# A change to a kernel

A Trainium2 kernel in raw Bass. Each change is traced through the code before it is run; then its result is given, and at the end why.

## The inputs

From the reference program:

~~~python
D_MODEL = 1024
BATCH = 1
SEQ = 512
DEPTH = 2
DEC_BATCH = 8
DEC_SEQ = 16
PAST_LEN = 256
CHUNK = 64
N_EVEN = (DEPTH + 1) // 2
N_ODD = DEPTH // 2
RMS_EPS = 1e-6
LN_EPS = 1e-5
CONF_DIM = 512
CONF_WIDTH = 31
SSD_HEADS = 8
SSD_HEAD_DIM = 64
SSD_DIM = SSD_HEADS * SSD_HEAD_DIM
SSD_STATE = 128
SSD_GROUPS = 2
SSD_CONV = 4
SSD_XBC = SSD_DIM + 2 * SSD_GROUPS * SSD_STATE
SSD_CHUNK = CHUNK
EV_PROJ = 2 * CONF_DIM + SSD_DIM + SSD_XBC + SSD_HEADS
EV_MIX = CONF_DIM + SSD_DIM
SC_DIM = 512
SC_WIDTH = 3
FOX_HEADS = 8
FOX_HEAD_DIM = 64
FOX_DIM = FOX_HEADS * FOX_HEAD_DIM
Q_BLOCK = 128
OD_PROJ = 3 * SC_DIM + 3 * FOX_DIM + FOX_HEADS
OD_MIX = SC_DIM + FOX_DIM
MEM_TOKENS = 256
MEM_HEADS = 4
MEM_HEAD_DIM = 128
MEM_DIM = MEM_HEADS * MEM_HEAD_DIM
FFN_DIM = -(-8 * D_MODEL // (3 * 256)) * 256
kernel_name = 'hybrid_stream_encoder_step'
~~~

The reference program's inputs, by name, type and shape:

~~~text
x_prompt: float32 [1, 512, 1024]
x_sample: float32 [8, 16, 1024]
state_conf_conv: float32 [1, 8, 30, 512]
state_ssd_conv: float32 [1, 8, 3, 1024]
state_ssd: float32 [1, 8, 8, 64, 128]
state_sconv: float32 [1, 8, 2, 512]
cache_fox_k: float32 [1, 8, 256, 8, 64]
cache_fox_v: float32 [1, 8, 256, 8, 64]
cache_fox_logf: float32 [1, 8, 256, 8]
cache_mem_k: float32 [2, 8, 256, 4, 128]
cache_mem_v: float32 [2, 8, 256, 4, 128]
mem_prompt: float32 [1, 256, 1024]
norm_mix_g: float32 [2, 1024]
norm_cross_g: float32 [2, 1024]
norm_mem_g: float32 [2, 1024]
norm_ffn_g: float32 [2, 1024]
ev_w_in: float32 [1, 1024, 2568]
ev_w_out: float32 [1, 1024, 1024]
conf_dw_w: float32 [1, 31, 512]
conf_dw_b: float32 [1, 512]
conf_ln_g: float32 [1, 512]
conf_ln_b: float32 [1, 512]
ssd_conv_w: float32 [1, 4, 1024]
ssd_conv_b: float32 [1, 1024]
ssd_dt_bias: float32 [1, 8]
ssd_a_log: float32 [1, 8]
ssd_d: float32 [1, 8]
ssd_norm_g: float32 [1, 512]
od_w_in: float32 [1, 1024, 3080]
od_w_out: float32 [1, 1024, 1024]
sconv_w: float32 [1, 3, 512]
fox_q_norm_g: float32 [1, 64]
fox_k_norm_g: float32 [1, 64]
fox_f_bias: float32 [1, 8]
xa_wq: float32 [2, 1024, 512]
xa_wk: float32 [2, 1024, 512]
xa_wv: float32 [2, 1024, 512]
xa_wo: float32 [2, 512, 1024]
xa_q_norm_g: float32 [2, 128]
xa_k_norm_g: float32 [2, 128]
ffn_w1: float32 [2, 1024, 2816]
ffn_w3: float32 [2, 1024, 2816]
ffn_w2: float32 [2, 2816, 1024]
~~~

## The kernel

This version passes the check below. Parts that the changes do not touch are left out, as marked.

~~~python
from contextlib import ExitStack
import numpy as np
import concourse.bass as bass
from concourse import mybir
F32 = mybir.dt.float32
F32R = mybir.dt.float32r
BF16 = mybir.dt.bfloat16
ALU = mybir.AluOpType
ACT = mybir.ActivationFunctionType
AX_X = mybir.AxisListType.X
P = 128
D = 1024
KD = D // P
SEQ, REQ, STEP = 512, 8, 16
NS = REQ * STEP
T = SEQ + NS
# ... lines 17 to 22 left out
CONF, CW = 512, 31
XBC, XW = 1024, 4
SC, SW = 512, 3
NH = 8
HD = 64
MH, MT = 4, 256
CPROMPT, CREQ = CW - 1 + SEQ, CW - 1 + STEP
CONF_ROW = CPROMPT + REQ * CREQ
XPROMPT, XREQ = XW - 1 + SEQ, XW - 1 + STEP
XBC_ROW = XPROMPT + REQ * XREQ
# ... lines 33 to 38 left out
RING = 4
WCH = 2048
LAYERS = 2
# ... lines 42 to 50 left out
PAR = {}
# ... lines 52 to 65 left out
TILE0 = {k: v[0] for k, v in TILE.items() if k != "_"}
APPLIED, NORM, _a, _m = {}, [], 0, 0
# ... lines 68 to 74 left out
    APPLIED[_n] = _a
# ... lines 76 to 93 left out
CHUNKS, CHUNK, PIECE0 = [], {}, {"_": 0}
def _chunks(name, count, width, ends):
    CHUNK[name] = len(CHUNKS)
# ... lines 97 to 146 left out
def xbc_tile(j):
    return TILE0["xbc"] + j
def fv_tile(c):
    return TILE0["fva"] + c if c < NCH - 1 else TILE0["fvb"]
def z_tile(j):
    return TILE0["z" + "ab"[j // 2]] + j % 2
# ... lines 153 to 169 left out
def build(nc, dram):
    ctx = ExitStack()
    with ctx:
        def sb(name, shape):
            return ctx.enter_context(nc.sbuf_tensor(name, shape, F32))
        def sem(name):
            return ctx.enter_context(nc.semaphore(name))
        const = sb("const", [P, CONST["_"]])
        par = sb("par", [P, PAR["_"]])
        def cst(name, rows=P):
            o, n = CONST[name]
            return const[0:rows, o:o + n]
        def cstb(name, rows=P):
            return cst(name, rows).bitcast(BF16)
# ... lines 184 to 189 stand in the diff
        ring = sb("ring", [P, RING, WCH])
        work = sb("work", [P, 4, T])
        sq = work[:, 0:2, :]
        with nc.sbuf_tensor("rstd_split", [P, 2, T], F32R) as rstd_r:
            pass
        rstd = sb("rstd", [P, 2, T])
        tmp = work[:, 2:4, :]
        mkT = sb("mkT", [P, LAYERS, MH, MT])
# ... lines 198 to 208 left out
        ARENA = 24064
        with nc.sbuf_tensor("front", [P, KD * T + ARENA], F32) as front:
# ... lines 211 to 223 left out
        def overlay(name, at, *shape):
            with ExitStack() as over:
                if at:
                    over.enter_context(nc.sbuf_tensor(name + "_room", [P, at], F32))
                return over.enter_context(nc.sbuf_tensor(name, [P, *shape], F32R))
        forget = overlay("forget", END_AT, SEQ)
        run_forget = overlay("run_forget", WS_AT, REQ // 2, KPAIR)
        run_query = overlay("run_query", WS_AT + FORGET_RUNS, REQ // 2, P)
        od_rows_r = overlay("od_rows", ODD, 8 * T)
        od_w = overlay("od_weights", OD_W, 2, KD, P)
        fox_hi = overlay("fox_high", FQK_AT, 4, T)
# ... lines 235 to 240 stand in the diff
        rows7 = overlay("ffn_rows", 0, PRODUCTS, 2, 4, T // 2)
        raw7 = front[:, 0:GS_AT].rearrange("p (o s k t) -> p o s k t", o=PRODUCTS, s=2, k=4)
        raw14 = front[:, 0:GS_AT].rearrange("p (o k t) -> p o k t", o=2 * PRODUCTS, k=4)
        with nc.sbuf_tensor("front_r", [P, KD * T + ARENA], F32R) as front_r:
            def split_rows(at, *shape):
                n = int(np.prod(shape))
                return front_r[:, KD * T + at:KD * T + at + n].rearrange("p (s k t) -> p s k t", s=shape[0], k=shape[1])
        hs = ctx.enter_context(nc.sbuf_tensor("h_split", [P, 2, KD, T], F32R))
        ctx.enter_context(nc.sbuf_tensor("rows_room", [P, GS_AT - 2 * KD * T], F32R))
        gs = ctx.enter_context(nc.sbuf_tensor("g_split", [P, 2, GK, T], F32R))
        ws = ctx.enter_context(nc.sbuf_tensor("w_split", [P, 2, 2, KD * P], F32R))
# ... lines 252 to 267 left out
        xbcp = r(KD, XBC_ROW)
        scan_room = r.at
        zs = r(4, T)
        memx = arena[:, scan_room:scan_room + KD * MT].rearrange("p (k m) -> p k m", k=KD)
        acc = r(4, T)
        xbcc = r(KD, T)
        xbcc_at = r.at - KD * T
# ... lines 275 to 348 left out
        def wo_chunk(l, i):
            at = (CHUNK[f"wo{l}"] + i) % RING
            return ring[:, at, 0:1024], ring_r[:, at, 1024:2048], ring_r[:, at, 0:1024]
        od_hi = [od_rows_r[:, (4 + k) * T:(5 + k) * T] for k in range(4)] + [fox_hi[:, j, :] for j in range(4)]
        od_lo = [od_rows_r[:, k * T:(k + 1) * T] for k in range(4)] + [rstd_r[:, i, :] for i in range(2)] \
            + [fox_low[:, i, :] for i in range(2)]
        fox_lo = [rstd_r, fox_low]
        def fv_low(s):
            return ring_r[:, (CHUNK["fv"] + s) % RING, :].rearrange("p (k n) -> p k n", k=KD)
        def fv_piece(i):
# ... lines 359 to 364 stand in the diff
                       for w in (ring, ring_r))
            return src, ev_w[:, i % 2], lo
        def odout_piece(i):
            at = (CHUNK["odout"] + i // 2) % RING
            src, lo = (w[:, at, :].rearrange("p (k n) -> p k n", k=KD)[:, :, i % 2 * P:(i % 2 + 1) * P]
                       for w in (ring, ring_r))
            return src, od_w[:, i % 2], lo
# ... lines 372 to 375 left out
        FLOG_ROWS = 64 + 32 + NH
# ... lines 377 to 385 left out
        G = [ctx.enter_context(nc.psum_tensor(f"G{i}", [P, 1024], F32)) for i in range(2)]
        S = ctx.enter_context(nc.psum_tensor("S", [P, 2, 512], F32))
        Q = ctx.enter_context(nc.psum_tensor("Q", [P, 2, 512], F32))
        QF = Q[:, :, :].rearrange("p a b -> p (a b)")
        HT = T // 2
        GF = [G[i][:, 512 - HT:512 + HT] for i in range(2)]
# ... lines 392 to 408 left out
        od_rows_hi, od_rows, od_high, od_split = map(sem, ("od_rows_hi", "od_rows", "od_high", "od_split"))
        op_high, op_low, sum_ready, up_done = map(sem, ("op_high", "op_low", "sum_ready", "up_done"))
        row_norm, row_sum, row_diff, row_high, row_low = map(
            sem, ("row_norm", "row_sum", "row_diff", "row_high", "row_low"))
        a_read, b_read, copied, c11_read, c12_read, c22_ready, g_left = map(
            sem, ("a_read", "b_read", "copied", "c11_read", "c12_read", "c22_ready", "g_left"))
        g_raw, g_high, g_ready, down_done, down_read = map(
            sem, ("g_raw", "g_high", "g_ready", "down_done", "down_read"))
        ev_rows_hi, ev_used, ev_rows, ev_high, ev_split = map(
            sem, ("ev_rows_hi", "ev_used", "ev_rows", "ev_high", "ev_split"))
        mem_scaled, mem_tok, mem_key_eps = map(sem, ("mem_scaled", "mem_tok", "mem_key_eps"))
# ... lines 420 to 425 stand in the diff
        chunk_in = [sem(f"chunk_in{i}") for i in range(RING)]
        tile_done = sem("tile_done")
        read = [sem(f"read{i}") for i in range(2)]
        S_done, Q_done = sem("S_done"), sem("Q_done")
        S_read = [sem(f"S_read{i}") for i in range(2)]
# ... lines 431 to 435 left out
        applied = sem("applied")
        mk_applied, pool_self = sem("mk_applied"), sem("pool_self")
        small_ready, outs = sem("small_ready"), sem("outs")
        conv, xconv, xbc_done = sem("conv"), sem("xconv"), sem("xbc_done")
        mixed, conv_added, h_free, early_outs = map(sem, ("mixed", "conv_added", "h_free", "early_outs"))
        dt_abs, dt_log, cs_ready, de_ready = map(sem, ("dt_abs", "dt_log", "cs_ready", "de_ready"))
        state_in, gated, gn_squared, gn_added = map(sem, ("state_in", "gated", "gn_squared", "gn_added"))
        scan_x, scan_b, scan_l, scan_e, scan_y, scan_s, scan_run = map(
            sem, ("scan_x", "scan_b", "scan_l", "scan_e", "scan_y", "scan_s", "scan_run"))
        btok_ready, lm_ready, ee_ready, run_off = map(sem, ("btok_ready", "lm_ready", "ee_ready", "run_off"))
# ... lines 446 to 466 left out
        def tile_wait(eng, n):
            eng.wait_ge(tile_done, n + 1)
        def read_wait(eng, n):
            eng.wait_ge(read[n % 2], n // 2 + 1)
        def padded(buf, j, pad, prompt, req, off):
            a = buf[:, j, off:off + SEQ]
            b = buf[:, j, prompt:prompt + REQ * req].rearrange("p (r t) -> p r t", r=REQ)
            return a, b[:, :, off:off + STEP]
        def piece(name, u, s):
# ... lines 476 to 481 left out
            parts = [split_weights(name, s, part).rearrange("p (k n) -> p k n", k=KD) for part in range(2)]
# ... lines 483 to 508 left out
        def up_operand(l, f, i):
            if f < PLAIN:
                w = ring[:, CHUNK[f"up{l}", f] % RING, :].rearrange("p (k n) -> p k n", k=KD)
                hi, lo = (ws[:, i, part, :].rearrange("p (k n) -> p k n", k=KD) for part in range(2))
# ... lines 513 to 544 left out
        def runs(ap):
            return ap.rearrange("p (r t) -> p r t", r=REQ)
        @block.sync
        def _(sp):
# ... lines 549 to 551 left out
            def load(c, idx, free):
                array, _, width, _ = CHUNKS[c]
                if free is not None:
                    done, count = free
                    sp.wait_ge(done, count)
                sp.dma_start(ring[:, c % RING, 0:width], dram[array][idx].rearrange("a p n -> (a p) n"))\
                    .then_inc(chunk_in[c % RING], 16)
# ... lines 559 to 564 left out
            for k in range(0, KD, 2):
                sp.dma_start(x[:, k:k + 2, :], dram["x"][:, k:k + 2, :]).then_inc(x_in[k // 2], 16)
            load(1, slice(1, 2), None)
            sp.dma_start(const[:, EARLY:], dram["const"][:, EARLY:]).then_inc(const_in, 16)
            def short_conv_states():
                sp.wait_ge(sc_in, 16 * 4)
                for j in range(4):
                    read_wait(sp, TILE0["cgu"] + 2 * j + 1)
                    sp.dma_start(dram["o_sc_p"][:, j], cgu[:, j, SEQ:SEQ + SW - 1]).then_inc(sc_out, 16)
                    sp.dma_start(dram["o_sc_s"][:, j], cgu[:, j, SPROMPT:].rearrange(
                        "p (r t) -> p r t", r=REQ)[:, :, STEP:]).then_inc(sc_out, 16)
# ... lines 576 to 581 stand in the diff
                if j == KD - 1:
                    sp.wait_ge(last_read, 1)
                    sp.dma_start(dram["o_y"][:, j, 0:HT], x[:, j, 0:HT]).then_inc(y_out, 16)
                sp.wait_ge(down_read, LAYERS * DOWNS - KD + j + 1)
                at = HT if j == KD - 1 else 0
                sp.dma_start(dram["o_y"][:, j, at:T], x[:, j, at:T]).then_inc(y_out, 16)
            sp.wait_ge(y_out, 16 * (KD + 1))
        @block.gpsimd
        def _(pool):
# ... lines 591 to 596 left out
            pool.wait_ge(x_in[-1], 16)
            for j in range(4):
                pool.dma_start(aglu[:, j, CPROMPT:].rearrange("p (r t) -> p r t", r=REQ)[:, :, 0:CW - 1],
                               dram["conf_state"][:, j]).then_inc(pads_in, 16)
            for j in range(KD):
                pool.dma_start(xbcp[:, j, XPROMPT:].rearrange("p (r t) -> p r t", r=REQ)[:, :, 0:XW - 1],
                               dram["xbc_state"][:, j]).then_inc(pads_in, 16)
            def memory_keys(l):
                for i in range(l * MH, (l + 1) * MH):
                    key = mkT[:, l, i % MH, :]
                    pool.wait_ge(rstd_ready, i + (3 if l else 2))
                    nc.gpsimd.tensor_tensor(key, key, rstd[:, (i + (0 if l else 1)) % 2, 0:MT], ALU.mult).then_inc(pool_self, 1)
# ... lines 609 to 623 stand in the diff
                    pool.wait_ge(xbc_done, 1)
                    pool.dma_start(h0T, dram["ssd_state"]).then_inc(state_in, 16)
                read_wait(pool, xbc_tile(j))
# ... lines 627 to 632 stand in the diff
            read_wait(pool, TILE0["mv1"])
            read_wait(pool, TILE0["mv1"] + 1)
            store(dram["o_mv"], mv[:, :, :, :])
            pool.wait_ge(state_ready, NCH - 1)
            store(dram["o_ssd_p"], hT)
            for i in range(2, 8):
                pool.wait_ge(ev_high, i - 1)
                src, hi, lo = evout_piece(i)
                nc.gpsimd.tensor_tensor(lo, src, hi.bitcast(F32), ALU.subtract).then_inc(ev_split, 1)
# ... lines 642 to 645 left out
            def cross_caches(l, pairs, after, values_after=None):
                tile_wait(pool, after)
                for n in pairs:
                    pool.dma_start(xcache[l][n][0], dram["mem_k"][l, n]).then_inc(xcache_in[n], 16)
                if values_after is not None:
                    tile_wait(pool, values_after)
                for n in pairs:
                    pool.dma_start(xcache[l][n][1], dram["mem_v"][l, n]).then_inc(xcache_in[n], 16)
            def output_low(l, i):
                pool.wait_ge(wo_high, 4 * l + i + 1)
                src, hi, lo = wo_chunk(l, i)
# ... lines 657 to 681 left out
            def low_part(q):
                pool.wait_ge(high, PIECE0["cgu"] + q + 1)
                name, u, s = PIECES1[q]
                src, hi, lo = piece(name, u, s)
# ... lines 686 to 743 left out
        def _(pe):
            nsq, nready, nstat = [0], [0], [0]
            nS, nQ = [0, 0], [0, 0]
            def mm(out, lhsT, rhs, start, stop, **kw):
                return nc.tensor.matmul(out, lhsT, rhs, start=start, stop=stop, **kw)
            def chunk(c):
                pe.wait_ge(chunk_in[c % RING], 16 * (c // RING + 1))
                return c % RING
            def begin(n, before=None):
                pe.wait_ge(read[n % 2], n // 2 if before is None else before)
                return G[n % 2]
            def project(n, wslot, col, KT, rhs, cols=256, width=T, normed=None, halfway=None, scaled=None):
                out = begin(n)
                wide = min(512, width)
                for k in range(KT):
                    if normed is not None:
                        pe.wait_ge(applied, normed + k)
                    if scaled is not None:
                        pe.wait_ge(scaled, k + 1)
                    w = ring[:, wslot, k * cols + col:k * cols + col + P]
                    first, last = k == 0, k == KT - 1
                    m = mm(out[:, 0:wide], w, rhs(k)[:, 0:wide], first, last)
                    if width > 512:
                        m = mm(out[:, 512:width], w, rhs(k)[:, 512:width], first, last)
                    if halfway is not None and k == KT // 2 - 1:
                        m.then_inc(halfway, 1)
                m.then_inc(tile_done, 1)
            def split_product(n, slot, p, KT, rhs, weights="up", before=None, normed=None, start=0, stop=True):
# ... lines 772 to 775 left out
                for k in range(KT):
                    if normed is not None:
                        pe.wait_ge(applied, normed + k)
                    for wpart, xpart in ((0, 0), (0, 1), (1, 0)):
                        w = split_weights(weights, slot, wpart)[:, k * P:(k + 1) * P]
                        for f in range(2):
                            fr = slice(f * HT, (f + 1) * HT)
# ... lines 783 to 786 left out
            def rows(buf):
                return lambda k: buf[:, k, :]
# ... lines 789 to 811 left out
            def projections(name, tiles, KT, rhs, cols=256, after=None, norm=None):
                normed = APPLIED[norm] - KD + 1 if norm else None
                for n in range(tiles):
                    if n % 2 == 0:
                        s = chunk(CHUNK[name] + n // 2)
                    project(TILE0[name] + n, s, n % 2 * P, KT, rhs, cols=cols, normed=None if n else normed)
                    if after:
                        after(n)
            def residual_stat(name, width=T):
                pe.wait_ge(added, ADDED0[name] + KD - 2)
# ... lines 822 to 835 stand in the diff
                read_wait(pe, n_parts)
                pe.wait_ge(const_in, 16)
                mm(out[0:NH, 0:512], cst("d8"), parts[:, 0:512], True, True)
                mm(out[0:NH, 512:T], cst("d8"), parts[:, 512:T], True, True).then_inc(tile_done, 1)
            def frame_major(n, lhs, sa, sc, beside):
                out = begin(n)
# ... lines 842 to 848 left out
                m.then_inc(tile_done, 1)
# ... lines 850 to 853 left out
            def memory_keys(l):
                for n in range(4):
# ... lines 856 to 859 left out
                    if l == 0 and n == 1:
# ... lines 861 to 866 left out
                        for m2 in range(2):
                            fr = slice(m2 * P, (m2 + 1) * P)
# ... lines 869 to 878 left out
            def memory_values(l):
                sa, sc = chunk(CHUNK[f"mv{l}"]), chunk(CHUNK[f"mv{l}"] + 1)
                beside = [{}, {}] if l else [{2: lambda: key_stat(0, 2), 5: lambda: key_stat(0, 3)},
                                             {5: lambda: residual_stat("x")}]
                for m2 in range(2):
                    frame_major(TILE0[f"mv{l}"] + m2, lambda k: memh[:, l, k, m2 * P:(m2 + 1) * P], sa, sc, beside[m2])
# ... lines 885 to 901 stand in the diff
            out = begin(n)
            pe.wait_ge(const_in, 16)
            pe.wait_ge(de_ready, 1)
            for v in range(2):
                for c in range(NCH):
                    at = (v * NCH + c) * NH
# ... lines 908 to 916 stand in the diff
                fr = slice(c * P, (c + 1) * P)
                pe.wait_ge(btok_ready, c)
                for j in range(4):
                    m = nc.tensor.transpose(scan_X[:, j * P:(j + 1) * P], xbcc[:, j, fr], ident)
                m.then_inc(scan_x, 1)
                pe.wait_ge(pm_ready, c)
                for gr in range(2):
                    mm(scan_CB[:, gr * P:(gr + 1) * P], xbcc[:, 4 + gr, fr], xbcc[:, 6 + gr, fr], True, True)
# ... lines 925 to 945 left out
            def scan_outputs(c):
                fr, b = slice(c * P, (c + 1) * P), c % 2
# ... lines 948 to 978 left out
            def scan_run_outputs():
                pe.wait_ge(state_in, 16)
                pe.wait_ge(crun_ready, 1)
                for gr in range(2):
                    for odd in range(2):
                        for q in range(4):
                            m = mm(scan_O[32 * q:32 * q + 32, gr * 256:(gr + 1) * 256], crun[:, gr, 2 * q + odd, :],
                                   h0T[:, 2 * q + odd, gr * 256:(gr + 1) * 256], odd == 0, odd == 1,
                                   tile_position=(0, 32 * q), skip_group_check=True)
                m.then_inc(scan_run, 1)
            def run_states(step):
# ... lines 990 to 993 left out
                for gr in range(2):
                    for i in range(2):
                        rows = slice(64 * (step // 2) + 32 * i, 64 * (step // 2) + 32 * i + 32)
# ... lines 997 to 1039 left out
            for i in range(2, 8):
# ... lines 1041 to 1044 left out
                for k in range(KD):
                    if i == 2:
                        pe.wait_ge(ev_rows, k + 1)
                    for part, (w, rhs) in enumerate(((w_hi, ev_hi), (w_hi, ev_lo), (w_lo, ev_hi))):
                        for f in range(2):
                            fr = slice(f * HT, (f + 1) * HT)
# ... lines 1051 to 1393 left out
            def odout_tile(i, ks):
# ... lines 1395 to 1399 left out
                for k in ks:
                    for part, (w, rhs) in enumerate(((w_hi, od_hi), (w_hi, od_lo), (w_lo, od_hi))):
                        for f in range(2):
                            fr = slice(f * HT, (f + 1) * HT)
# ... lines 1404 to 1441 left out
        def _(act):
            nsq, nsum, nstat, nself = [0], [0], [0], [0]
            def A(*a, **k):
                return nc.scalar.activation(*a, **k)
# ... lines 1446 to 1473 left out
            def evacuate(dst, n, func=ACT.Copy, width=T, out=G):
                tile_wait(act, n)
                A(dst, out[n % 2][:, 0:width], func).then_inc(read[n % 2], 1)
            def head_norms(dst, n0, tiles, scale, width=T, out=G, after=None, first=None, eps=0, last=None, ahead=None):
                for j in range(tiles):
                    if ahead:
                        ahead(j)
                    evacuate(dst(j), n0 + j, width=width, out=out)
                    if after:
                        after(j)
                    read_wait(act, n0 + j)
                    square(dst(j), width)
                    if first and j == 0:
                        first()
                    if j:
                        inv_std(1, scale, eps, width)
                if last:
                    last()
                inv_std(1, scale, eps, width)
# ... lines 1493 to 1515 left out
            def down_high(l, p, j):
# ... lines 1517 to 1520 left out
                A(hi, src, ACT.Copy).then_inc(high, 1)
# ... lines 1522 to 1526 left out
            def memory_scales():
# ... lines 1528 to 1531 left out
                A(r, QF[:, 0:MT], ACT.Ln, scale=1.0 / D, bias=small[:, 0:1]).then_inc(stat_read, 1)
                act.wait_ge(stat_read, nstat[0])
                own(A(mem_eps, r, ACT.Exp))
                A(r, r, ACT.Exp, scale=-0.5).then_inc(rstd_ready, 1)
            def memory_values(l, m2):
                if l:
                    evacuate(mv[:, l, m2, :], TILE0[f"mv{l}"] + m2, width=512)
                    return
# ... lines 1540 to 1549 stand in the diff
                if j == 1:
                    memory_scales()
                read_wait(act, n)
                square(key, MT)
                if j == 2:
                    inv_std(1, 1.0 / P, 5, MT)
            for j in range(1, 4):
                inv_std(1, 1.0 / P, 5, MT)
# ... lines 1558 to 1613 stand in the diff
            n = TILE0["tok"]
            tile_wait(act, n)
            A(toks[:, :, :, :].rearrange("p a b c -> p (a b c)"), G[n % 2][:, 0:2 * NCH * NH], ACT.Copy)
            A(decay[:, :, :].rearrange("p a b -> p (a b)"), G[n % 2][:, 512:512 + NSEG * NH], ACT.Exp)\
                .then_inc(read[n % 2], 1)
            for j in range(6, KD):
                xbc_silu(j)
            z_gate(2)
            act.wait_ge(h_free, 1)
            for k in range(4):
                act.wait_ge(applied, APPLIED["var"] - 3 + k)
                A(h[:, k, :], acc[:, k, :], ACT.Silu, scale=pr("lng", k), bias=pr("lnb", k)).then_inc(mixed, 1)
# ... lines 1626 to 1630 left out
            def chunk_squares(c):
                fr = slice(c * P, (c + 1) * P)
# ... lines 1633 to 1679 left out
            def cross_and_ffn(l):
                act.wait_ge(outs, 16 * (ODD_OUTS if l else SCAN_OUTS))
                first = NX * l
                def exps(it):
# ... lines 1684 to 1687 left out
                    for sl in range(2):
                        m = A(xP[:, it % 3, sl, :], S[:, b, sl * MT:(sl + 1) * MT], ACT.Exp, scale=SCALE_X,
                              bias=stats[:, b, 2 + sl:3 + sl], accum_out=stats[:, b, 4 + sl:5 + sl])
# ... lines 1691 to 1709 left out
                t0 = TILE0[f"q{l}"]
                head_norms(lambda j: xq[l][:, j, :], t0, 4, 1.0 / P, eps=5, out=GF,
                           after=beside_head,
# ... lines 1713 to 1888 left out
            head_norms(lambda j: fqk[:, FQK[j], :], TILE0["fqk"], 8, 1.0 / HD, out=GF,
                       after=fqk_splits, eps=5, ahead=lambda j: fox_exps(0) if j == 7 else None,
# ... lines 1891 to 1925 left out
        def _(dve):
# ... lines 1927 to 1932 left out
            def norm(pairs, gain, width=T):
# ... lines 1934 to 1967 left out
            def low_row(out, j, gain, rows):
                dve.wait_ge(h_hi, rows + j + 1)
                hi, lo = (out[part][j] if isinstance(out, list) else out[:, part, j, :] for part in range(2))
# ... lines 1971 to 1973 left out
            def low_part(name, u, s, i=0):
                dve.wait_ge(high, i * (2 * RING) + (PIECE0[name] + 2 * u + s + 1))
                src, hi, lo = piece(name, u, s)
# ... lines 1977 to 1994 left out
            def add_key_eps(j):
                at = SQUARE0["mk0"] + j
                dve.wait_ge(sq_ready, at + 1)
                v.scalar_tensor_tensor(out=sq[:, at % 2, 0:MT], in0=mem_eps, scalar=1e-6, in1=sq[:, at % 2, 0:MT],
                                       op0=ALU.mult, op1=ALU.add).then_inc(mem_key_eps, 1)
# ... lines 2000 to 2002 left out
            for k in range(KD):
                v.scalar_tensor_tensor(out=memh[:, 1, k, :], in0=memx[:, k, :], scalar=pr("mem1", k),
                                       in1=rstd[:, 0, 0:MT], op0=ALU.mult, op1=ALU.mult).then_inc(applied, 1)
            add_key_eps(2)
            add_key_eps(3)
            nnorm[0] += 5
            for i in range(KD // 2):
                dve.wait_ge(x_in[i], 16)
# ... lines 2011 to 2016 stand in the diff
                tile_wait(dve, n)
                v.tensor_scalar(dtb[:, 1, :], G[n % 2][0:NH, 0:T], pr("dtb", 0, NH), None, ALU.add)\
                    .then_inc(read[n % 2], 1)
                read_wait(dve, n)
                v.scalar_tensor_tensor(out=dtb[:, 2, :], in0=dtb[:, 1, :], scalar=-1.0, in1=dtb[:, 1, :],
                                       op0=ALU.mult, op1=ALU.max).then_inc(dt_abs, 1)
            def subtract_mean():
                m = nnorm[0]
                dve.wait_ge(rstd_ready, m + 1)
                for k in range(4):
                    v.tensor_tensor(acc[:, k, :], acc[:, k, :], rstd[:, m % 2, :], ALU.subtract)\
                        .then_inc(applied, 1)
                nnorm[0] += 1
            taps_done = [0]
# ... lines 2031 to 2044 stand in the diff
            dve.wait_ge(pads_in, 16 * 12)
            dve.wait_ge(small_ready, 3)
            for j in range(4):
                n = TILE0["glu"] + 2 * j
# ... lines 2049 to 2056 stand in the diff
            step_sizes()
            conv_taps(8 * CW - taps_done[0])
            def conv_sum(first, ready, part):
                m = nnorm[0]
                total = rstd[:, m % 2, :]
                dve.wait_ge(mk_applied, NORM[m - 2][1])
                for k in range(1, 4):
# ... lines 2064 to 2066 left out
                    v.tensor_tensor(total, part(0) if k == 1 else total, part(k), ALU.add).then_inc(conv_added, 1)
            conv_sum(0, lambda k: dve.wait_ge(conv, 8 * CW), lambda k: acc[:, k, :])
            one = cst("ones", NH)[:, 0:1]
            def decay_sums():
# ... lines 2071 to 2093 left out
                for at, w, s0, ns in ((0, P, 0, 4), (SEQ, STEP, 4, REQ)):
                    seg = lambda row: dtb[:, row, at:at + w * ns].rearrange("p (s t) -> p s t", s=ns)
                    ins = v.tensor_tensor(seg(2), seg(3), csend[:, s0:s0 + ns].unsqueeze(2).broadcast_to([NH, ns, w]),
                                          ALU.subtract)
                ins.then_inc(cs_ready, 1)
            done = 0
            for j in range(KD):
                if j == 3:
                    subtract_mean()
                if j == 4:
# ... lines 2104 to 2121 stand in the diff
            dve.wait_ge(rstd_ready, m + 1)
            for k in range(4):
                v.tensor_tensor(acc[:, k, :], acc[:, k, :], rstd[:, m % 2, :], ALU.mult).then_inc(applied, 1)
            nnorm[0] += 1
            read_wait(dve, TILE0["tok"])
# ... lines 2127 to 2146 left out
            def scan_results(c):
                fr, b = slice(c * P, (c + 1) * P), c % 2
# ... lines 2149 to 2195 left out
            def cross_and_ffn(l):
# ... lines 2197 to 2223 left out
                def results(it):
# ... lines 2225 to 2227 left out
                    if it < 8:
                        qt, hh = cross_item(it)
                        hi, lo = (xo[l][:, part, hh:hh + 2, qt * P:(qt + 1) * P] for part in range(2))
# ... lines 2231 to 2239 left out
                def run_results(it):
                    n = TILE0[f"xt{l}"] + it - 8
                    tile_wait(dve, n)
                    for part in range(2):
                        for sl in range(2):
                            at = SEQ + (2 * (it - 8) + sl) * 2 * STEP
                            for odd in range(2):
# ... lines 2247 to 2249 left out
                                hi, lo = (xo[l][:, i, odd::2, at:at + 2 * STEP].rearrange("p g (e t) -> p e g t", e=2)
# ... lines 2251 to 2344 left out
                def plain_steps(f):
                    u = l * PLAIN + f
                    g, tiles = gate[f % 2], [FT[l][USE["up", f, s] % 4] for s in range(2)]
                    rows = (range(2), range(2, 6), range(6, 10), range(10, 11))[f]
# ... lines 2349 to 2403 left out
                def down_low(p, j):
                    name = f"down{l}{p}"
                    dve.wait_ge(high, PIECE0[name] + j + 1)
                    src, hi, lo = piece(name, j, j % 2)
# ... lines 2408 to 2439 left out
            def run_state_sums(step):
                g = 4 * (step // 2) + step % 2
                rows = h0T[:, g:g + 3:2, :]
                dve.wait_ge(run_state, step + 1)
                dve.wait_ge(run_decayed, 1)
                v.tensor_tensor(rows, rows, S[:, :, :], ALU.add).then_inc(run_added, 1)
# ... lines 2446 to 2449 left out
            def evout_rows(j):
                if j == 0:
                    dve.wait_ge(ev_used, 2)
                    evout_low_rows(range(4, 6))
                    tile_wait(dve, TILE0["evout"] + 1)
                    evout_low_rows(range(6, KD))
                query_row(0, "evout", j)
# ... lines 2457 to 2462 stand in the diff
            cross_and_ffn(0)
            m = nnorm[0]
            odd_std, odd_var = rstd[:, m % 2, :], rstd[:, (m + 1) % 2, :]
            nnorm[0] += 1
            def fv_low_part(i):
                dve.wait_ge(fv_high_done, i + 1)
                src, hi, lo = fv_piece(i)
                v.tensor_tensor(lo, src, hi.bitcast(F32), ALU.subtract).then_inc(fv_split, 1)
            def forget_sums():
                n = TILE0["f"]
                tile_wait(dve, n)
                v.tensor_tensor(fl, G[n % 2][0:NH, 0:T], odd_std[0:NH], ALU.mult).then_inc(read[n % 2], 1)
                read_wait(dve, n)
# ... lines 2476 to 2549 left out
            def request_low(e):
                lo = slice(64 * e + 32, 64 * e + 32 + NH)
                own(v.tensor_tensor(run_forget[lo, :, :], flog[64 * e:64 * e + NH, :, :],
                                    run_forget[64 * e:64 * e + NH, :, :].bitcast(F32), ALU.subtract))
            def request_queries():
                rows = slice(0, FLOG_ROWS)
# ... lines 2556 to 2560 left out
            def query_blocks():
                dve.wait_ge(run_zero, 2)
                for e in range(2):
                    half = slice(64 * e, 64 * e + 64)
# ... lines 2565 to 2713 left out
    par = np.zeros((P, PAR["_"]), f32)
# ... lines 2715 to 2729 left out
    put("xw", taps(a["ssd_conv_w"][0]))
# ... lines 2731 to 2788 left out
    dram = {k[3:]: nc.dram_tensor(k, v.shape, F32, kind="ExternalInput").ap() for k, v in arrays.items()}
    for k, s in out_shapes.items():
        dram[k] = nc.dram_tensor(k, s, F32, kind="ExternalOutput").ap()
# ... lines 2792 to 2813 left out
~~~

## The check

Each version is built for the chip and then run in the instruction-level simulator with its race detector on. The run must end, and the outputs must be finite and agree with the reference within bounds. A version can fail by a data race, a semaphore race, a deadlock, NaN or inf, wrong values, a read of memory that it has not written, or a refusal by the build. The simulator fills memory that was never written with NaN and refuses most reads of bytes that still belong to an earlier tile.

## Change 1, to the kernel above

~~~diff
--- before.py
+++ after.py
@@ -184,6 +184,8 @@
         def pr(name, i=0, rows=P):
             o = PAR[name][0] + i
             return par[0:rows, o:o + 1]
+        with nc.sbuf_tensor("resid_split", [P, KD, T], F32R) as x_hi:
+            pass
         x = sb("resid", [P, KD, T])
         with nc.sbuf_tensor("ring_split", [P, RING, WCH], F32R) as ring_r:
             pass
@@ -235,6 +237,7 @@
         fox_low = overlay("fox_low", FV_AT + NCH * 512, 2, T)
         fv_hi = overlay("fv_high", FV_HI, KD, 512)
         ev_lo = overlay("ev_low", 0, KD, T)
+        h_lo = overlay("mix_low", 0, KD, T)
         EV_AT = 4 * CONF_ROW + KD * XBC_ROW
         ev_hi = overlay("ev_high", KD * T + EV_AT, KD, T)
         ev_w = overlay("ev_weights", KD * T + ARENA - 2 * KD * P, 2, KD, P)
@@ -359,6 +362,20 @@
             half = slice(4 * (i % 2), 4 * (i % 2) + 4)
             src = ring[:, (CHUNK["fv"] + i // 2) % RING, :].rearrange("p (k n) -> p k n", k=KD)[:, half]
             return src, fv_hi[:, half, i // 2 * 256:(i // 2 + 1) * 256], fv_low(i // 2)[:, half]
+        def front_tile(n):
+            return TILE0["glu"] + n if n < 8 else xbc_tile(n - 8) if n < 16 else z_tile(n - 16)
+        def front_chunk(n):
+            name, i = ("glu", n) if n < 8 else ("xbc", n - 8) if n < 16 else ("z", n - 16)
+            return CHUNK[name] + i // 2
+        def front_piece(n):
+            src, lo = (w[:, front_chunk(n) % RING, :].rearrange("p (k n) -> p k n", k=KD)[:, :, n % 2 * P:(n % 2 + 1) * P]
+                       for w in (ring, ring_r))
+            return src, lo
+        ZS_AT, HT_AT = KD * T + scan_room, xbcc_at + KD * T + 8 * T
+        def front_hi(n):
+            places = {18: (HT_AT, HT_AT + 512), 19: (ZS_AT + 2048, HT_AT + 1024)}
+            ats = places.get(n, (ZS_AT + n % 2 * 1024, ZS_AT + n % 2 * 1024 + 512))
+            return [front_r[:, at:at + 512].rearrange("p (k n) -> p k n", k=4) for at in ats]
         def evout_piece(i):
             at = (CHUNK["evout"] + i // 2) % RING
             src, lo = (w[:, at, :].rearrange("p (k n) -> p k n", k=KD)[:, :, i % 2 * P:(i % 2 + 1) * P]
@@ -420,6 +437,8 @@
         wo_high, wo_split = sem("wo_high"), sem("wo_split")
         rtok_done, fv_high_done, fv_split, wf_ready = map(sem, ("rtok_done", "fv_high_done", "fv_split", "wf_ready"))
         h_hi, q_eps, silu = map(sem, ("h_hi", "q_eps", "silu"))
+        mix_high, mix_low, mix_used = map(sem, ("mix_high", "mix_low", "mix_used"))
+        front_high, front_split, xfirst = map(sem, ("front_high", "front_split", "xfirst"))
         ones_in, const_in, par_in, mem_in, pads_in = map(
             sem, ("ones_in", "const_in", "par_in", "mem_in", "pads_in"))
         x_in = [sem(f"x_in{i}") for i in range(KD // 2)]
@@ -576,6 +595,10 @@
             for c in range(2, len(CHUNKS)):
                 if c == CHUNK["fqk"]:
                     short_conv_states()
+                if c == CHUNK["q0"]:
+                    tile_wait(sp, z_tile(3))
+                    for k in range(0, KD, 2):
+                        sp.dma_start(x[:, k:k + 2, :], dram["x"][:, k:k + 2, :]).then_inc(x_in[k // 2], 16)
                 idx = CHUNKS[c][1]
                 load(c, slice(idx, idx + 1), slot_free(c))
             for j in range(KD):
@@ -609,15 +632,31 @@
                     pool.wait_ge(pool_self, i + 1)
                     nc.gpsimd.tensor_scalar(key, key, pr(f"xk{l}"), 1.0, ALU.mult, ALU.mult)\
                         .then_inc(mk_applied, 1)
+            def front_low(n):
+                pool.wait_ge(front_high, n)
+                src, lo = front_piece(n)
+                for half, hi in enumerate(front_hi(n)):
+                    ks = slice(4 * half, 4 * half + 4)
+                    ins = nc.gpsimd.tensor_tensor(lo[:, ks], src[:, ks], hi.bitcast(F32), ALU.subtract)
+                ins.then_inc(front_split, 1)
             memory_keys(0)
+            for n in range(1, 3):
+                front_low(n)
             pool.wait_ge(pads_in, 16 * 12)
             for j in range(4):
+                if j in (1, 2):
+                    front_low(2 * j + 2)
+                if j < 3:
+                    front_low(2 * j + 3)
                 read_wait(pool, TILE0["glu"] + 2 * j + 1)
                 store(dram["o_conf_p"][:, j], aglu[:, j, SEQ:SEQ + CW - 1], early=True)
                 store(dram["o_conf_s"][:, j], aglu[:, j, CPROMPT:].rearrange(
                     "p (r t) -> p r t", r=REQ)[:, :, STEP:], early=True)
             memory_keys(1)
+            for n in range(8, 10):
+                front_low(n)
             for j in range(KD):
+                front_low(10 + j)
                 if j == 6:
                     pool.wait_ge(early_outs, 16 * EARLY_OUTS)
                     pool.wait_ge(conv, 8 * CW)
@@ -627,6 +666,8 @@
                 store(dram["o_xbc_p"][:, j], xbcp[:, j, SEQ:SEQ + XW - 1], early=j == 0)
                 store(dram["o_xbc_s"][:, j], xbcp[:, j, XPROMPT:].rearrange(
                     "p (r t) -> p r t", r=REQ)[:, :, STEP:], early=j == 0)
+            for n in range(18, 20):
+                front_low(n)
             stores_landed()
             pool.wait_ge(mk_applied, LAYERS * MH)
             store(dram["o_mk"], mkT[:, :, :, :])
@@ -822,14 +863,16 @@
                 nready[0] += KD - 1
                 stat(0, 2, ones, width, src=rstd[:, nstat[0] % 2, :])
                 stat(1, 2, ones, width)
-            def narrow(n, wname, rows_of):
+            def narrow(n, wname, *parts):
                 out = begin(n)
                 pe.wait_ge(par_in if wname == "wdt" else wf_ready, 16 if wname == "wdt" else 1)
-                for k in range(KD):
-                    q, o = k % 4, PAR[wname][0] + k * NH
-                    rows, w = slice(32 * q, 32 * q + 32), par[:, o:o + 32]
-                    mm(out[rows, 0:512], w, rows_of[:, k, 0:512], k < 4, k >= 4, tile_position=(0, 32 * q))
-                    m = mm(out[rows, 512:T], w, rows_of[:, k, 512:T], k < 4, k >= 4, tile_position=(0, 32 * q))
+                for part, rows_of in enumerate(parts):
+                    for k in range(KD):
+                        q, o = k % 4, PAR[wname][0] + k * NH
+                        rows, w = slice(32 * q, 32 * q + 32), par[:, o:o + 32]
+                        ends = part == 0 and k < 4, part == len(parts) - 1 and k >= 4
+                        mm(out[rows, 0:512], w, rows_of[:, k, 0:512], *ends, tile_position=(0, 32 * q))
+                        m = mm(out[rows, 512:T], w, rows_of[:, k, 512:T], *ends, tile_position=(0, 32 * q))
                 m.then_inc(tile_done, 1)
             def narrow_sum(n, n_parts, parts):
                 out = begin(n)
@@ -885,17 +928,44 @@
             def conv_stat(adds):
                 pe.wait_ge(conv_added, adds)
                 stat(0, 1, ones, src=rstd[:, nstat[0] % 2, :])
+            def front_plain():
+                begin(TILE0["glu"])
+                out, s = GF[TILE0["glu"] % 2], chunk(CHUNK["glu"])
+                for k in range(KD):
+                    pe.wait_ge(applied, APPLIED["mix0"] - KD + 1 + k)
+                    for f in range(2):
+                        fr = slice(f * HT, (f + 1) * HT)
+                        m = mm(out[:, fr], ring[:, s, k * 256:k * 256 + P], h[:, k, fr], k == 0, k == KD - 1)
+                    m.then_inc(mix_used if k < KD - 1 else tile_done, 1)
+            def front_project(n, halfway=None):
+                begin(front_tile(n))
+                out = GF[front_tile(n) % 2]
+                pe.wait_ge(front_split, n)
+                hi, lo = front_hi(n), front_piece(n)[1]
+                for k in range(KD):
+                    if n == 1:
+                        pe.wait_ge(mix_low, k + 1)
+                    for part, (w, xs) in enumerate(((hi[k // 4][:, k % 4, :], x_hi), (hi[k // 4][:, k % 4, :], h_lo),
+                                                    (lo[:, k, :], x_hi))):
+                        for f in range(2):
+                            fr = slice(f * HT, (f + 1) * HT)
+                            m = mm(out[:, fr], w, xs[:, k, fr], k + part == 0, k == KD - 1 and part == 2)
+                    if halfway is not None and k == KD // 2 - 1:
+                        m.then_inc(halfway, 1)
+                m.then_inc(tile_done, 1)
             memory_keys(0)
             memory_values(0)
-            projections("glu", 8, KD, rows(h), norm="mix0")
-            narrow(TILE0["dtp"], "wdt", h)
+            front_plain()
+            for n in range(1, 8):
+                front_project(n)
+            narrow(TILE0["dtp"], "wdt", x, h)
             memory_keys(1)
             narrow_sum(TILE0["dt"], TILE0["dtp"], dt_parts)
             memory_values(1)
-            projections("xbc", 8, KD, rows(h), after=lambda n: n == 5 and conv_stat(3))
-            s = chunk(CHUNK["z"])
-            for n in range(2):
-                project(z_tile(n), s, n % 2 * P, KD, rows(h))
+            for n in range(8, 18):
+                front_project(n)
+                if n == 13:
+                    conv_stat(3)
             nready[0] += 4
             conv_stat(6)
             n = TILE0["tok"]
@@ -908,9 +978,8 @@
                     nc.tensor.transpose(out[:, at:at + NH], dtb[:, 1 + v, c * P:(c + 1) * P], ident[0:NH, 0:NH])
             mm(out[:, 512:512 + NSEG * NH], ones[0:NH, :], cdiag[:, :, :].rearrange("p a b -> p (a b)"), True, True)\
                 .then_inc(tile_done, 1)
-            s = chunk(CHUNK["z"] + 1)
-            for n in range(2, 4):
-                project(z_tile(n), s, n % 2 * P, KD, rows(h), halfway=h_free if n == 3 else None)
+            front_project(18)
+            front_project(19, halfway=h_free)
             RUN, CSK = NCH - 1, 64 + NH
             hotb, selb = cstb("hotb", CSK), cstb("selb", CSK)
             def scan_ahead(c):
@@ -1540,10 +1609,6 @@
                 n = TILE0["mv0"] + m2
                 tile_wait(act, n)
                 A(mv[:, 0, m2, :], G[n % 2][:, 0:512], ACT.Copy, scale=mem_rtok[:, m2:m2 + 1]).then_inc(read[n % 2], 1)
-            def memory(l):
-                head_norms(lambda j: mkT[:, l, j, :], TILE0[f"mk{l}"], 4, 1.0 / P, MT)
-                for m2 in range(2):
-                    memory_values(l, m2)
             for j in range(4):
                 n, key = TILE0["mk0"] + j, mkT[:, 0, j, :]
                 evacuate(key, n, width=MT)
@@ -1558,56 +1623,98 @@
             for k in range(KD):
                 act.wait_ge(x_in[k // 2], 16)
                 square(x[:, k, :])
+            def front_high_part(n):
+                c = front_chunk(n)
+                act.wait_ge(chunk_in[c % RING], 16 * (c // RING + 1))
+                if n >= 3:
+                    tile_wait(act, front_tile(n - 2))
+                for half, hi in enumerate(front_hi(n)):
+                    ins = A(hi, front_piece(n)[0][:, 4 * half:4 * half + 4], ACT.Copy)
+                ins.then_inc(front_high, 1)
             memory_values(0, 0)
+            act.wait_ge(applied, APPLIED["mem"])
+            front_high_part(1)
             residual_inv_std(2)
             memory_values(0, 1)
+            for k in range(KD):
+                act.wait_ge(applied, APPLIED["mix0"] - KD + 1 + k)
+                A(x_hi[:, k, :], h[:, k, :], ACT.Copy).then_inc(mix_high, 1)
+            front_high_part(2)
             t0 = TILE0["glu"]
             for j in range(4):
                 if j >= 2:
                     read_wait(act, t0 + 2 * (j - 2) + 1)
-                evacuate(tmp[:, j % 2, :], t0 + 2 * j, ACT.Sigmoid)
+                evacuate(tmp[:, j % 2, :], t0 + 2 * j, ACT.Sigmoid, out=GF)
+                if j in (1, 2):
+                    front_high_part(2 * j + 2)
+                if j < 3:
+                    front_high_part(2 * j + 3)
             act.wait_ge(par_in, 16)
             evacuate(dt_parts, TILE0["dtp"])
             log_exp_table()
-            memory(1)
+            head_norms(lambda j: mkT[:, 1, j, :], TILE0["mk1"], 4, 1.0 / P, MT)
+            front_high_part(8)
+            memory_values(1, 0)
+            front_high_part(9)
+            memory_values(1, 1)
             def xbc_rows(j):
                 n = xbc_tile(j)
                 tile_wait(act, n)
                 a, b = padded(xbcp, j, XW - 1, XPROMPT, XREQ, XW - 1)
-                A(a, G[n % 2][:, 0:SEQ], ACT.Copy)
-                A(b, runs(G[n % 2][:, SEQ:T]), ACT.Copy).then_inc(read[n % 2], 1)
+                A(a, GF[n % 2][:, 0:SEQ], ACT.Copy)
+                A(b, runs(GF[n % 2][:, SEQ:T]), ACT.Copy).then_inc(read[n % 2], 1)
+            def xbc_first(j):
+                act.wait_ge(conv, 8 * CW)
+                read_wait(act, xbc_tile(j))
+                a, b = padded(xbcp, j, 0, XPROMPT, XREQ, 0)
+                for out, src in ((S[:, j % 2, :], a), (runs(tmp[:, j % 2, SEQ:T]), b)):
+                    ins = A(out, src, ACT.Identity, scale=pr("xw", j * XW), bias=pr("xb", j))
+                ins.then_inc(xfirst, 1)
             def xbc_silu(j):
-                act.wait_ge(xconv, 2 * XW * (j + 1))
-                A(xbcc[:, j, :], tmp[:, j % 2, :], ACT.Silu).then_inc(xbc_done, 1)
+                act.wait_ge(xconv, 2 * (XW - 1) * (j + 1))
+                A(xbcc[:, j, 0:SEQ], S[:, j % 2, :], ACT.Silu)
+                A(xbcc[:, j, SEQ:T], tmp[:, j % 2, SEQ:T], ACT.Silu).then_inc(xbc_done, 1)
+                if j + 2 < KD:
+                    xbc_first(j + 2)
             def z_gate(j):
-                evacuate(zs[:, j, :], z_tile(j), ACT.Silu)
+                evacuate(zs[:, j, :], z_tile(j), ACT.Silu, out=GF)
             act.wait_ge(dt_abs, 1)
             own(A(dtb[:, 2, :], dtb[:, 2, :], ACT.Exp, scale=-1.0))
             A(small[0:NH, 3:4], pr("alog", 0, NH), ACT.Exp)
             A(dtb[:, 2, :], dtb[:, 2, :], ACT.Ln, bias=small[0:NH, 2:3]).then_inc(dt_log, 1)
-            act.wait_ge(applied, APPLIED["mem"])
-            for j in range(6):
+            for j in range(4):
                 xbc_rows(j)
+                front_high_part(10 + j)
             for j in range(2):
-                xbc_silu(j)
+                xbc_first(j)
+            xbc_silu(0)
+            xbc_rows(4)
+            front_high_part(14)
+            xbc_silu(1)
+            xbc_rows(5)
+            front_high_part(15)
             r = sums(1)
             A(r, QF[:, 0:T], ACT.Copy).then_inc(stat_read, 1)
             act.wait_ge(stat_read, nstat[0])
             A(r, r, ACT.Copy, scale=1.0 / CONF).then_inc(rstd_ready, 1)
             xbc_silu(2)
             xbc_rows(6)
+            front_high_part(16)
             act.wait_ge(applied, APPLIED["mean"])
             for k in range(4):
                 square(acc[:, k, :])
+            xbc_rows(7)
+            front_high_part(17)
             xbc_silu(3)
-            xbc_rows(7)
             z_gate(0)
+            front_high_part(18)
             xbc_silu(4)
             log_exp_table()
             act.wait_ge(cs_ready, 1)
             A(dtb[:, 2, :], dtb[:, 2, :], ACT.Exp, scale=-1.0).then_inc(de_ready, 1)
             nc.scalar.preload_act_table_set("silu_and_others")
             z_gate(1)
+            front_high_part(19)
             xbc_silu(5)
             log_exp_table()
             inv_std(1, 1.0 / CONF, eps=1)
@@ -2011,6 +2118,13 @@
             for j in range(KD):
                 add_square("x", j)
             norm_x("mix0")
+            for k in range(KD):
+                if k < KD - 1:
+                    dve.wait_ge(mix_used, k + 1)
+                else:
+                    tile_wait(dve, TILE0["glu"])
+                dve.wait_ge(mix_high, k + 1)
+                v.tensor_tensor(h_lo[:, k, :], h[:, k, :], x_hi[:, k, :].bitcast(F32), ALU.subtract).then_inc(mix_low, 1)
             nnorm[0] += 4
             def step_sizes():
                 n = TILE0["dt"]
@@ -2031,14 +2145,16 @@
             def conv_taps(count):
                 for at in range(taps_done[0], taps_done[0] + count):
                     j, w, i = at // (2 * CW), at % (2 * CW) // 2, at % 2
-                    out = (acc[:, j, 0:SEQ], runs(acc[:, j, SEQ:T]))[i]
+                    part = (S[:, 0, :], runs(S[:, 1, 0:NS]))[i]
+                    out = (acc[:, j, 0:SEQ], runs(acc[:, j, SEQ:T]))[i] if w == CW - 1 else part
                     src = padded(aglu, j, 0, CPROMPT, CREQ, w)[i]
                     tap = pr("cw", j * CW + w)
+                    if at >= 2:
+                        dve.wait_ge(conv, at - 1)
                     if w == 0:
                         ins = v.tensor_scalar(out, src, tap, pr("cb", j), ALU.mult, ALU.add)
                     else:
-                        dve.wait_ge(conv, at - 1)
-                        ins = v.scalar_tensor_tensor(out=out, in0=src, scalar=tap, in1=out,
+                        ins = v.scalar_tensor_tensor(out=out, in0=src, scalar=tap, in1=part,
                                                      op0=ALU.mult, op1=ALU.add)
                     ins.then_inc(conv, 1)
                 taps_done[0] += count
@@ -2049,8 +2165,8 @@
                 read_wait(dve, n)
                 tile_wait(dve, n + 1)
                 a, b = padded(aglu, j, CW - 1, CPROMPT, CREQ, CW - 1)
-                v.tensor_tensor(a, tmp[:, j % 2, 0:SEQ], G[(n + 1) % 2][:, 0:SEQ], ALU.mult)
-                v.tensor_tensor(b, runs(tmp[:, j % 2, SEQ:T]), runs(G[(n + 1) % 2][:, SEQ:T]), ALU.mult)\
+                v.tensor_tensor(a, tmp[:, j % 2, 0:SEQ], GF[(n + 1) % 2][:, 0:SEQ], ALU.mult)
+                v.tensor_tensor(b, runs(tmp[:, j % 2, SEQ:T]), runs(GF[(n + 1) % 2][:, SEQ:T]), ALU.mult)\
                     .then_inc(read[(n + 1) % 2], 1)
                 read_wait(dve, n + 1)
                 conv_taps(32 if j < 3 else 44)
@@ -2104,18 +2220,15 @@
                     decay_sums()
                     conv_sum(3, lambda k: dve.wait_ge(sq_ready, 24 + k + 1), lambda k: sq[:, k % 2, :])
                 read_wait(dve, xbc_tile(j))
-                if j >= 2:
-                    dve.wait_ge(xbc_done, j - 1)
-                out = (tmp[:, j % 2, 0:SEQ], runs(tmp[:, j % 2, SEQ:T]))
-                for w in range(XW):
+                dve.wait_ge(xfirst, j + 1)
+                out = (S[:, j % 2, :], runs(tmp[:, j % 2, SEQ:T]))
+                for w in range(1, XW):
                     for i in range(2):
                         src = padded(xbcp, j, 0, XPROMPT, XREQ, w)[i]
-                        if w == 0:
-                            ins = v.tensor_scalar(out[i], src, pr("xw", j * XW), pr("xb", j), ALU.mult, ALU.add)
-                        else:
+                        if w > 1:
                             dve.wait_ge(xconv, done - 1)
-                            ins = v.scalar_tensor_tensor(out=out[i], in0=src, scalar=pr("xw", j * XW + w),
-                                                         in1=out[i], op0=ALU.mult, op1=ALU.add)
+                        ins = v.scalar_tensor_tensor(out=out[i], in0=src, scalar=pr("xw", j * XW + w),
+                                                     in1=out[i], op0=ALU.mult, op1=ALU.add)
                         ins.then_inc(xconv, 1)
                         done += 1
             m = nnorm[0]
@@ -2457,6 +2570,8 @@
                 if 2 <= j < 6:
                     run_state_sums(j - 2)
             n = TILE0["evout"]
+            for i in range(KD // 2):
+                dve.wait_ge(x_in[i], 32)
             dve.wait_ge(ev_used, 1)
             evout_low_rows(range(4))
             add_residual("evout", evout_rows, tmp[:, 0, :], GF, {i: G[(n + i) % 2][:, 0:T] for i in range(2)})
~~~

### Trace

1. The hunks in order.
 - `x_hi`: an F32R alias at the address of `x` ("resid").
 - `h_lo`: an overlay at front offset 0, aliasing `h`.
 - `front_tile/front_chunk/front_piece/front_hi`: weight parts in the arena; low parts in place in the ring.
 - Semaphores `mix_high, mix_low, mix_used, front_high, front_split, xfirst`.
 - sync: reloads `x` before chunk `q0`, with `x_in` going to 32.
 - pool: `front_low(1..19)`.
 - PE: `narrow` takes several parts; `front_plain`, `front_project`; the z tiles move to `front_project`.
 - ACT: high parts, `x_hi`, GF evacuations, `xbc_first`, and `xbc_silu` from S.
 - DVE: `h_lo`, conv taps through S, GF gating, three xbc taps, and an `x_in` wait of 32.

2. Aliasing of `x` and `x_hi`. `with nc.sbuf_tensor("resid_split", [P, KD, T], F32R) as x_hi: pass` releases before `x = sb("resid", ...)`, so both get one address and size. ACT writes `x_hi[:, k]` after `applied >= APPLIED["mix0"] - KD + 1 + k`. Who still reads `x[:, k]`? `norm_x("mix0")` on DVE reads it to make `h[:, k]` and increments `applied`; ACT's own `square(x[:, k, :])` is earlier, and its result was consumed for the std. Closed by the `applied` wait.

3. `h_lo` over `h`. The front tensor begins with KD * T for `h`, and the overlay is at 0, so `h_lo[:, k]` is the same bytes as `h[:, k]`. DVE writes it in place after `mix_used >= k+1` (k<7) or glu tile 0 done, and `mix_high >= k+1`. `front_plain` reads `h[:, k]` for both f halves, then increments `mix_used`; at k=7 the increment goes to `tile_done`. PE completes in order, so both halves are covered. ACT reads h before `mix_high`. Closed. The product is hi*hi + hi*lo + lo*hi, and `narrow(..., x, h)` sums both parts with an F32 view, x_hi + h_lo = h.

4. `narrow` flags. With two parts, starts are at part 0, k<4 and stops at part 1, k>=4. Each quadrant q has one start per column range, the ranges 0:512 and 512:640 lying in different banks. Part 0, k>=4 has neither, which accumulates. This keeps the output in `out[:, 0:T]`, and `evacuate(dt_parts, ...)` keeps the default G. These agree.

5. GF halves. HT = 320, `GF = G[i][:, 192:832]`; each half lies in one bank, 192:512 and 512:832. `a` is GF 0:512 and `b` is GF 512:640, that is G 704:832. Sigmoid, gating, xbc and z all switched to GF, matching the producers `front_plain` and `front_project`. Left-out places using those tiles beyond these cannot be seen.

6. Reads gate: `begin(n)` waits `read[n%2] >= n//2`, unchanged in value. Tile order: glu 0..7, dtp, mk1, dt, mv1, xbc 0..7, z0,z1, tok, z2,z3 — the same order as before, so `tile_done` counts match.

7. Ring slots. RING is 4, so a chunk stays resident until `slot_free(c)`, a left-out function based on tile completion. `front_piece` low parts are written in place in the slot by pool after `front_high >= n`, and read by PE after `front_split >= n`. Piece 1 is the second column half of glu chunk 0; `front_plain` reads columns 0:128 of that chunk, `k * 256 : +128`, disjoint from `n % 2 * P`. Tile n's completion frees the slot, since pool's writes precede PE's read. Closed by `front_split`.

8. `front_hi` places. n%2 selects ZS_AT + 0/512 or +1024/1536. zs is 4 * 640 = 2560 wide. Rewriting for n>=3 waits tile n-2. The earlier occupant of ZS_AT is `memx`, 8*256 = 2048 wide, covering exactly those 2048; piece 1 waits `applied >= APPLIED["mem"]`, after the last memx reader on DVE. ACT's own squares precede it. For n=18, the place is HT_AT, HT_AT+512; for n=19, ZS_AT+2048..2560 and HT_AT+1024.

9. Question: does `z_gate` overwrite live pieces? `z_gate(0)` writes zs 0:640, pieces 16's halves 0:512 and 512:1024 being even and piece 17's at 1024:2048. It waits tile z0 = front tile 16, so piece 16 is spent. `z_gate(1)` writes 640:1280, overlapping piece 17's 1024:1280; it waits z1 = front 17. Piece 18 is in HT; piece 19's first half is at 2048:2560, inside zs tile 3 (1920:2560), and z_gate(3) waits front 19. `z_gate(2)` is 1280:1920, clear. Closed.

10. HT_AT = xbcc_at + KD*T + 8*T is the first word after xbcc in the arena, named for hT. Its span is 1536 words. Its next writer is the chunk scan. `h0T` is loaded by pool at j==6 after `xbc_done >= 1`; the layout lines after xbcc are left out, so whether HT_AT+1024 overlaps something else live cannot be formed. The name HT_AT suggests hT with 512 words, followed by two more 512-word states or scratch.

11. ACT's order against deadlock. ACT: `front_high_part(1)`, residual std, values, x_hi, part 2, then j=0 evacuates glu0, part 3 (waits tile glu1, n-2=1), j=1 evacuates glu2 (front 2, needs split 2), part 4 (tile 2), part 5 (tile 3; PE's tile 3 needs `read` of tile 1, done by DVE's gate after ACT's j=0 sigmoid). DVE's j=0 gate then conv taps 32, j=1. Tile 3 needs part 3, present. j=2: evacuate glu4, parts 6 (tile 4), 7 (tile 5, needs read tile 3 from DVE j=1, sigmoid 2 present). Pool order 1,2; j=0: 3, then wait read tile1; j=1: 4,5; j=2: 6,7. Same order as ACT. Pool j=1 waits glu3 read only after 4 and 5. No cycle.

12. Middle: ACT mk1 head norms, part 8 (tile 6), mv1 0, part 9 (tile 7). Pool `memory_keys(1)` before 8. Pool does the mk1 norms itself and needs only `rstd_ready`. Then parts 10..13 follow xbc_rows 0..3, each waiting tile 8..11, already evacuated. `xbc_first(0)` waits `conv >= 8*CW` = 248; DVE's `conv_taps` after `step_sizes` supplies this, needing only dt. Part 14 follows xbc_rows(4), which follows `xbc_silu(0)`: needs `xconv` 6 from DVE j=0, after `conv_sum`'s first adds. Those wait `mk_applied`, a pool count from `memory_keys(1)`, reached.

13. PE `conv_stat(3)` now runs after n==13, formerly n==5 of xbc: the same point. ACT reaches `sums(1)` after part 15; tile 13 needs part 13, present. `xbc_rows(6)` needs tile 14, part 14 present, PE past stat. DVE j=2 requires xfirst 3: `xbc_silu(0)` issues `xbc_first(2)`. DVE j=3: `subtract_mean` needs the rstd, given before `xbc_silu(2)`. j=4: conv_sum(3) needs squares from ACT after xbc_rows(6), part 16; xfirst 5 comes in xbc_silu(2). ACT squares alternate through sq slots; DVE j=3 precedes. ACT's last two of these squares wait on DVE's `conv_sum(3)` at j==4, while DVE j=3 needs, besides that rstd, `xfirst` 4 from `xbc_silu(1)`. No cycle.

14. Pool: front_low(10+j), then read_wait xbc j. j=6: front_low 16, `early_outs`, `xbc_done >= 1`; j=7: front_low 17, then 18, 19. Tile 16 needs part 16, given before. Pool's j==6 DMA of `h0T` could sit where part 18 or 19 goes, which step 10 leaves to unseen layout.

15. S banks. DVE conv partials use S[:,0] and S[:,1,0:128]; at>=2 waits `conv >= at-1`, so the same stream is ordered. PE's S use before is the stat into Q (`QF`). `xbc_first` writes S after conv 248. xbc j in bank j%2: ACT first, DVE taps, ACT silu, then first(j+2) by ACT: its WAW/RAR follows its own Silu read in-order; xconv wait 6(j+1) covers DVE. Can DVE on bank 0 coincide with ACT on bank 1? Different banks. Prior PSUM reads of S by memory work: stats use Q.

16. `tmp` in `xbc_first`: prior tmp readers are glu gates, closed by `conv`. First xconv wait: w==1 waits xfirst; w=2 waits `done - 1`. For j=0, w=2, i=0: done=2, wait 1. Correct.

17. Reload of x: sync waits tile z3, the last x_hi read; DVE waits `x_in[i] >= 32` before the residual. Chunk loads behind it continue. `x_in` waits of 16 still hold.

18. Forecast: the riskiest accesses are the HT_AT places against unseen buffers; in view, every overwrite closes on `tile_wait(act, front_tile(n - 2))`, `applied`, `mix_used` and `front_split`. A pass is forecast.

Verdict before the run: it passes the check (chance of passing: 66 in 100).

### Result

The version read memory that it had not written, or went out of bounds.

~~~text
RuntimeError: Attempt to read data for sbuf tensor resid (id: 9) accessed memory that's potentially conflicting with
  - resid_split (line 187, 
~~~

## Trying a fix

The printed part of the message, cut after "line 187,", refuses a read through `resid` (id 9, the buffer `x`) of bytes last written through `resid_split`, that is `x_hi`. ACT writes `x_hi[:, k, :]` after `norm_x("mix0")` has read `x`. PE then runs `front_plain` and `front_project` 1 to 7, and `narrow(TILE0["dtp"], "wdt", x, h)` reads the same bytes under the old name before sync reloads `x`. The order is sound, but the tensor named is not the current owner. Step 3 judged only the sum. The same call reads `h` after DVE wrote `h_lo` there, the same slip. A repair has to read both parts through their owners and keep fp32 operands, so both arguments become `bitcast(F32)` views. Copying back to `x` would destroy the split that later tiles need.

~~~diff
--- before.py
+++ after.py
@@ -959,5 +959,5 @@
             for n in range(1, 8):
                 front_project(n)
-            narrow(TILE0["dtp"], "wdt", x, h)
+            narrow(TILE0["dtp"], "wdt", x_hi[:, :, :].bitcast(F32), h_lo[:, :, :].bitcast(F32))
             memory_keys(1)
             narrow_sum(TILE0["dt"], TILE0["dtp"], dt_parts)
~~~

The operands keep their bytes, shape and fp32 type, while the names become those of the last writers. PE has already waited for all eight `mix_low` counts, so no wait or count changes. The later read of `x` follows its reload under its own name. What remains is a second fault that this one hid, most likely at the `HT_AT` places or in the new use of `S`, whose neighbours are partly left out. A pass is the likelier outcome. Chance of passing: 73 in 100.

The patched version failed with a data race.

~~~text
RaceCondition: Single-core race (core 0)
WRITE(S) without proper synchronization with prior op READ(S) which is Activation instruction #114, but this WRITE is only synchronized with Activation instructions through #111.
Prior Instruction I-13482 : ACT Activation wait:S[xconv]>=6 out=[dt.float32@front_set+19216:[[29184, 128], [1, 512]]] in=[dt.float32@S_set:[[1024, 128], [1, 512]], 0, 1, 0] func=ActivationFunctionType.Silu 
Current Instruction I-13486 : ACT Activation wait:S[read0]>=13 out=[dt.float32@S_set:[[1024, 128], [1, 512]]] in=[dt.float32@front_set+10094:[[29184, 128], [1, 512]], dt.float32@par_set+362:[[397, 128], [1, 1]], dt.float32@par_set+336:[[397, 128], [1, 1]], 0] func=ActivationFunctionType.Identity 
~~~

### A second try, on top of the first

No refused read of `resid` is reported now: the first fault is gone, and another one that it hid shows, a write-after-read race on `S`. The prior read, #114 with `xconv` >= 6, is the first `Silu` of `xbc_silu(0)`, from `S[:, 0, :]`. The current write, with `read0` >= 13, is the `Identity` of `xbc_first(2)` into the same slot; ACT has waited only through #111. The change put both on ACT and dropped DVE's `xbc_done` wait. Step 15 trusted issue order, which is not completion. `xconv` covers DVE's taps, not ACT's own Silu. The write to `tmp[:, j % 2, SEQ:T]` slips likewise. The repair has to wait for `xbc_silu(j - 2)`: its last Silu brings `xbc_done` to j - 1. Placed in `xbc_first`, the wait covers both outputs and every j from 2 to 7.

~~~diff
--- before.py
+++ after.py
@@ -1666,4 +1666,6 @@
             def xbc_first(j):
                 act.wait_ge(conv, 8 * CW)
+                if j >= 2:
+                    act.wait_ge(xbc_done, j - 1)
                 read_wait(act, xbc_tile(j))
                 a, b = padded(xbcp, j, 0, XPROMPT, XREQ, 0)
~~~

`xbc_first(j + 2)` is called just after `xbc_silu(j)` issues increment j + 1, so the wait counts work already issued and adds no cycle. No semaphore total changes, and DVE inherits the order through `xfirst`. The glu and first xbc tiles have run, which weighs for the patch. Still untested are the `HT_AT` places, the scan's first use of `S` and the reload of `x`, partly behind left-out lines. Chance of passing: 72 in 100.

The patched version passed the check.

The run confirms that `act.wait_ge(xbc_done, j - 1)` cures the race on `S`; the first edit cures only the naming and moves no data. The `h_lo` argument and the `tmp` reuse were not tested alone, and the patched version was not run on a chip. "The change put both on ACT" is false: `xbc_silu` ran there before, and only the first tap moved. Nothing of the change is given up.

## Why change 1 failed

The check's rule decides the first fault: most reads of bytes that still belong to another tensor are refused. Before the change this call of `narrow` read `h`, not `x`, and under its own name. Only the checker objects: the values and waits were already right.

The second fault's rule is that ACT's issue order does not count as completion: a write over bytes that its own earlier instruction reads needs a wait or an explicit drain. Before the change DVE's first tap had it, `dve.wait_ge(xbc_done, j - 1)`.

The trace in hindsight. Step 3 went wrong. It closed with "`narrow(..., x, h)` sums both parts with an F32 view, x_hi + h_lo = h". No view is there: neither argument is derived from `x_hi` or `h_lo`. The arithmetic was right and the ownership was assumed. Step 2 had already put the two names at one address, but asked only who still read the old `x` before the overwrite, never who read `x` after it.

Step 4 examined the start and stop flags of the same call without the names of its operands. The pool line `hi.bitcast(F32)` and DVE's `x_hi[:, k, :].bitcast(F32)` showed how this code reads such bytes as F32 under the owner's name; the bare `x, h` beside them stood out.

Step 15 left the reuse of `S` to ACT's own order ("follows its own Silu read in-order"). The first try's run refused exactly that. Step 16 generalised too far: "prior tmp readers are glu gates" holds for the first `xbc_first` in each slot; from j=2 the prior reader is `xbc_silu(j - 2)`. Step 18 carried this on: its "in view, every overwrite closes" is false, for the overwrites of `S` and `tmp` in `xbc_first` from j=2 are in view and no wait closed them. In the patched version one wait in `xbc_first` covers both buffers. The removed DVE lines `if j >= 2:` and the wait below it were the clue: the write had moved to ACT, and its wait had not moved with it.

To carry over. When a change gives one address two tensor names, list every read after the new name's write and check that it goes through that name (a bitcast view of it) or follows a rewrite under its own name; equal bytes and correct semaphores do not satisfy this checker. When a write moves to another engine, move its wait too, even if the earlier reader is on that same engine, unless a wait that the new engine already makes covers that read.
